# A change to a kernel

A Trainium2 kernel in raw Bass. Each change is traced through the code before it is run; then its result is given, and at the end why.

## The inputs

From the reference program:

~~~python
D_MODEL = 1024
BATCH = 1
SEQ = 512
DEPTH = 1
N_HEADS = 8
HEAD_DIM = 64
V_DIM = 2 * HEAD_DIM
QK_WIDTH = N_HEADS * 2 * HEAD_DIM
ATTN_WIDTH = N_HEADS * V_DIM
Q_BLOCK = 128
SSM_WIDTH = D_MODEL // 2
SSM_GROUP = 16
SSM_GROUPS = SSM_WIDTH // SSM_GROUP
SSM_STATE = 64
DT_MIN = 1e-3
DT_MAX = 1e-1
D_FF = 4 * D_MODEL
N_BUCKETS = 32
MAX_DISTANCE = 128
EPS = 1e-6
IN_WIDTH = 2 * QK_WIDTH + ATTN_WIDTH + SSM_WIDTH + 2 * D_MODEL
SPLITS = [QK_WIDTH, 2 * QK_WIDTH, 2 * QK_WIDTH + ATTN_WIDTH,
          2 * QK_WIDTH + ATTN_WIDTH + SSM_WIDTH,
          2 * QK_WIDTH + ATTN_WIDTH + SSM_WIDTH + D_MODEL]
kernel_name = 'hybrid_diffattn_s5_gated_block'
~~~

The reference program's inputs, by name, type and shape:

~~~text
x: float32 [1, 512, 1024]
g_mix: float32 [1, 1024]
w_in: float32 [1, 1024, 5632]
lambda_q1: float32 [1, 64]
lambda_k1: float32 [1, 64]
lambda_q2: float32 [1, 64]
lambda_k2: float32 [1, 64]
subln_g: float32 [1, 128]
rel_bias: float32 [32, 8]
ssm_a_re: float32 [1, 32, 64]
ssm_a_im: float32 [1, 32, 64]
ssm_log_dt: float32 [1, 32]
ssm_b_re: float32 [1, 32, 64, 16]
ssm_b_im: float32 [1, 32, 64, 16]
ssm_c_re: float32 [1, 32, 16, 64]
ssm_c_im: float32 [1, 32, 16, 64]
ssm_d: float32 [1, 512]
w_glu: float32 [1, 512, 2048]
w_out: float32 [1, 1024, 1024]
g_mlp: float32 [1, 1024]
w1: float32 [1, 1024, 4096]
w2: float32 [1, 4096, 1024]
g_final: float32 [1024]
~~~

## The kernel

This version passes the check below. Parts that the changes do not touch are left out, as marked.

~~~python
import math
from contextlib import ExitStack
import numpy as np
import concourse.bass as bass
from concourse import mybir
from concourse.alu_op_type import AluOpType as ALU
ACT = mybir.ActivationFunctionType
F32 = mybir.dt.float32
F32R = mybir.dt.float32r
P = 128
SEQ, D_MODEL = 512, 1024
N_HEADS, HEAD_DIM, V_DIM = 8, 64, 128
SSM_WIDTH, SSM_GROUP, SSM_GROUPS, SSM_STATE = 512, 16, 32, 64
# ... lines 14 to 18 left out
TOK = SEQ // P
KT = D_MODEL // P
UT = SSM_WIDTH // P
PAIRS = SSM_GROUPS // 2
CHUNK = 8
# ... lines 24 to 29 stand in the diff
U_BT, U_TAPS, U_DRIVE = 10, 13, 15
CHUNKS_FF, UPS, TILES = 4, 8, 4
PRODUCTS = 7
STEPS = UPS + 2 * PRODUCTS
N_UNITS = U_MLP + STEPS * CHUNKS_FF
A11, A12, A22, S1, S2, S3, S4 = range(7)
ORDER = (A11, A12, S2, S1, S3, S4, A22)
PLUS = 10
LAST_FF = CHUNKS_FF - 1
COL_Q, COL_K, COL_V, COL_U, COL_GA, COL_GS = 0, 1024, 2048, 3072, 3584, 4608
B_SCORE, B_WT, B_O, B_QK, B_Y, B_S, B_T = 0, 2, 3, 4, 5, 4, 4
def bucket_onehot():
    rel = SEQ - 1 - np.arange(BIAS_W)
# ... lines 43 to 48 left out
def build(nc, x, g_mix, w_in, lambda_q1, lambda_k1, lambda_q2, lambda_k2, subln_g, rel_bias,
# ... lines 50 to 61 left out
    def sem(name):
        return ctx.enter_context(nc.semaphore(name))
# ... lines 64 to 73 left out
    BT = sb("BT", [P, PAIRS, 2, P])
    UTc = sb("UTc", [P, PAIRS, P])
    CL = sb("CL", [P, 2, PAIRS, CHUNK + 1, SSM_GROUP])
    S = sb("S", [P, 2, PAIRS, CHUNKS])
    qT = sb("qT", [P, 2, SEQ])
    kT = sb("kT", [P, 2, SEQ])
    bias = sb("bias", [P, 2, SEQ])
# ... lines 81 to 88 left out
    cols = sb("cols", [P, 2 * KT + UT])
# ... lines 90 to 92 left out
    ms = sb("ms", [P, 3, 2, TOK])
    rstd = sb("rstd", [P, 3, TOK])
# ... lines 95 to 102 left out
    eps_t = sb("eps_t", [P, 1])
# ... lines 104 to 111 left out
    frow = sb("frow", [N_HEADS, BIAS_W], offset=pt + 20992)
# ... lines 113 to 138 left out
    gT_hi = sb("gT_hi", [P, UT, SEQ], F32R, offset=at["qT"])
    gT_lo = sb("gT_lo", [P, UT, SEQ], F32R, offset=at["bias"])
    zt = sb("zt", [P, 2, SEQ], offset=at["Pm"] + 4096)
    x2 = sb("x2", [P, TOK, D_MODEL], offset=at["BT"])
# ... lines 143 to 145 left out
    fa_hi = sb("fa_hi", [P, 7, TILES, 256], F32R, offset=at["mixA"])
    fa_lo = sb("fa_lo", [P, 7, TILES, 256], F32R, offset=at["S"])
    fr = sb("fr", [P, 2, SEQ], offset=at["mixA"] + 28672)
    diag = sb("diag", [P, TOK, P], offset=at["mixA"] + 28672)
    ones = sb("ones", [P, P], offset=at["mixA"] + 28672 + 2048)
    fs = sb("fs", [P, 2, 2, SEQ], offset=at["CL"])
    gfin = sb("gfin", [P, D_MODEL], offset=at["CL"] + 8192)
    fsum = sb("fsum", [P, 4, 256], offset=at["CL"] + 12288)
    whole = sb("whole", [P, 2, SEQ], offset=at["CL"] + 12288)
    junk = sb("junk", [P, 512], offset=at["wT"])
    rows_rstd = sb("rows_rstd", [P, SEQ], offset=at["wT"] + 2048)
    ps = ctx.enter_context(nc.psum_tensor("ps", [P, 8, 512], F32))
    g1_col, g2_col, d_col = cols[:, 0:KT], cols[:, KT:2 * KT], cols[:, 2 * KT:2 * KT + UT]
# ... lines 159 to 170 stand in the diff
    raw_in = [sem(f"raw_in{i}") for i in range(RING)]
    w_hi_done = sem("w_hi_done"); w_lo_done = sem("w_lo_done"); unit_used = sem("unit_used")
    ident_set = sem("ident_set"); tiles_set = sem("tiles_set")
    x_squared = sem("x_squared"); x_sq = sem("x_sq"); ms_sum = sem("ms_sum")
    scale_ready = sem("scale_ready"); x_rt = sem("x_rt"); x_rstd = sem("x_rstd"); x_scaled = sem("x_scaled")
    turned = sem("turned"); hT_hi_done = sem("hT_hi_done"); hT_lo_done = sem("hT_lo_done")
    u_ready = sem("u_ready"); u_copied = sem("u_copied")
    nat_ready = sem("nat_ready"); nat_copied = sem("nat_copied"); nat_added = sem("nat_added")
    gates_done = sem("gates_done"); zt_used = sem("zt_used")
    cols_turned = sem("cols_turned"); cols_copied = sem("cols_copied")
    prep = sem("prep"); lam_dots = sem("lam_dots"); args_ready = sem("args_ready")
    prm_ready = sem("prm_ready"); prm_copied = sem("prm_copied"); prep_act = sem("prep_act")
    prm_turned = sem("prm_turned")
    bb_done = sem("bb_done"); bb_spread = sem("bb_spread"); spread_set = sem("spread_set"); c_turned = sem("c_turned"); c_packed = sem("c_packed")
    u_stored = sem("u_stored"); u_loaded = sem("u_loaded"); u_paired = sem("u_paired"); ut_turned = sem("ut_turned"); ut_copied = sem("ut_copied")
    BL_done = sem("BL_done"); bt_turned = sem("bt_turned"); bt_copied = sem("bt_copied"); CL_done = sem("CL_done")
    taps_mm = sem("taps_mm"); taps_set = sem("taps_set"); taps_stored = sem("taps_stored"); toep_in = sem("toep_in")
    drive_mm = sem("drive_mm"); drive_read = sem("drive_read"); states_done = sem("states_done")
    CL_kept = sem("CL_kept"); CL_crossed = sem("CL_crossed"); S_turned = sem("S_turned")
    y_mm = sem("y_mm"); y_copied = sem("y_copied"); y_stored = sem("y_stored"); y_loaded = sem("y_loaded"); y_ordered = sem("y_ordered")
    y_turned = sem("y_turned"); gelu_done = sem("gelu_done")
# ... lines 192 to 205 left out
    def unit_source(u):
# ... lines 207 to 219 left out
        if u < U_MLP:
            return row_unit(w_out, 256 * ((u - U_OUT) % 4), 512 * ((u - U_OUT) // 4))
    NATS = 3 * 12
# ... lines 223 to 234 left out
    B11, B12, B22, B21 = (raw_pair(m) for m in range(4))
    def raw_landed(eng, c, m, down):
        if m < RING:
            eng.wait_ge(raw_in[m], 16 * (U_MLP // RING + 2 * c + down + 1))
        else:
# ... lines 240 to 259 stand in the diff
        if c < 2:
            return U_V + 4 * c + 3
        if c < 4:
            return U_GA + 4 * (c - 2) + 3
        if c < 6:
# ... lines 265 to 282 left out
    def wait_rows(eng, c, t):
        if t < TOK - 1:
            eng.wait_ge(nat_ready, (TOK - 1) * c + t + 1)
        else:
            eng.wait_ge(unit_used, last_unit(c) + 1)
    def slot_units(n):
        h, i = n // TOK, n % TOK
        if i % 2 == 0 and h < N_HEADS - 1:
# ... lines 291 to 293 left out
    def _(sp):
        for t in range(TOK):
            sp.dma_start(mixA[:, t, :], x[0, P * t:P * t + P, :]).then_inc(x_in[t], 16)
        def load_raw(u):
            if u >= RING:
                sp.wait_ge(w_lo_done, u - RING + 1)
            dst = raw[:, u % RING, :]
            src = unit_source(u)
            sp.dma_start(dst.rearrange("p (k n) -> p k n", k=src.shape[1]), src).then_inc(raw_in[u % RING], 16)
        def load_bias(h):
            if h >= 2:
                sp.wait_ge(score_read, 2 * TOK * (h - 1))
# ... lines 306 to 313 stand in the diff
                         (ssm_a_re[0].rearrange("(i two) s -> i (two s)", two=2), prm[:, 0, :]),
                         (ssm_a_im[0].rearrange("(i two) s -> i (two s)", two=2), prm[:, 1, :])):
            sp.dma_start(dst, src).then_inc(prm_in, 16)
        for src, dst in ((bass.AP(subln_g.tensor, 0, [[0, P], [1, V_DIM]]), gsub[:, :]),
                         (bass.AP(lambda_q1.tensor, 0, [[0, P], [1, HEAD_DIM]]), lamv[:, 0, 0, :]),
                         (bass.AP(lambda_k1.tensor, 0, [[0, P], [1, HEAD_DIM]]), lamv[:, 0, 1, :]),
                         (bass.AP(lambda_q2.tensor, 0, [[0, P], [1, HEAD_DIM]]), lamv[:, 1, 0, :]),
                         (bass.AP(lambda_k2.tensor, 0, [[0, P], [1, HEAD_DIM]]), lamv[:, 1, 1, :]),
# ... lines 322 to 328 left out
            sp.dma_start(dst, src).then_inc(consts_in, 16)
        def load_u():
            sp.wait_ge(u_stored, 16)
            for g2 in range(2):
                src = bass.AP(u_dram.tensor, 256 * g2, [[CHUNK * SSM_WIDTH, CHUNKS], [SSM_WIDTH, CHUNK], [1, 256]])
# ... lines 334 to 338 left out
        def load_toep():
# ... lines 340 to 342 left out
            for t in range(CHUNK):
                src = bass.AP(taps_dram.tensor, SSM_GROUP * (CHUNK - 1 - t),
                              [[row, SSM_GROUP], [SSM_GROUP * row, SSM_GROUPS], [1, P]])
                sp.dma_start(toep[SSM_GROUP * t:SSM_GROUP * t + SSM_GROUP, :, :], src).then_inc(toep_in, 16)
        def cross_cl():
            sp.wait_ge(CL_done, 2)
            sp.dma_start(CLx[64:128, 0, :, :], CL[0:64, 1, :, 1:CHUNK + 1, :].rearrange("p i t h -> p i (t h)")).then_inc(CL_crossed, 16)
            sp.dma_start(CLx[0:64, 1, :, :], CL[64:128, 0, :, 1:CHUNK + 1, :].rearrange("p i t h -> p i (t h)")).then_inc(CL_crossed, 16)
        def turn_states():
            sp.wait_ge(states_done, 2)
            for g2 in range(2):
                for ri in range(2):
                    sp.dma_start(Sx[64 * ri:64 * ri + 64, g2, :, :], S[64 * g2:64 * g2 + 64, ri, :, :]).then_inc(S_turned, 16)
        def move_y():
            sp.wait_ge(y_copied, UT)
            for g2 in range(2):
                dst = bass.AP(y_dram.tensor, 256 * g2, [[CHUNK * SSM_WIDTH, CHUNKS], [SSM_WIDTH, CHUNK], [1, 256]])
                src = y_sb[64 * g2:64 * g2 + 64, :, :, :].rearrange("p t i h -> p t (i h)")
                sp.dma_start(dst, src).then_inc(y_stored, 16)
        def load_y():
            sp.wait_ge(y_stored, 32)
# ... lines 364 to 372 stand in the diff
            if u == U_QK:
                load_bias(0)
                load_bias(1)
            if u == U_QK + 1:
# ... lines 377 to 383 left out
            if U_QK + 6 <= u < U_QK + 6 + 2 * (N_HEADS - 2) and u % 2 == 0:
                load_bias((u - U_QK - 6) // 2 + 2)
            if u == U_OUT:
                sp.wait_ge(y_mm, UT)
                for t in range(TOK):
                    sp.dma_start(x2[:, t, :], x[0, P * t:P * t + P, :]).then_inc(x_again, 16)
                sp.dma_start(gfin[:, :], bass.AP(g_final.tensor, 0, [[0, P], [1, D_MODEL]])).then_inc(gfin_in, 16)
        def load_block(m, src):
            landed = raw_in[m] if m < RING else raw2_in[m - RING]
            sp.dma_start(raw_slot(m).rearrange("p (k n) -> p k n", k=src.shape[1]), src).then_inc(landed, 16)
        for c in range(CHUNKS_FF):
            for n in range(UPS):
                if c == 0 and n < RING:
                    sp.wait_ge(w_lo_done, U_MLP + n - RING + 1)
                elif c == 0:
                    sp.wait_ge(y_turned, UT)
                else:
                    sp.wait_ge(w_sum, 4 * c)
                    sp.wait_ge(w_lo_done, product_unit(c - 1, (2, 4, 5, 6)[n // 2], n % 2) + 1)
                load_block(n, up_source(c, n))
            for m in range(UPS):
# ... lines 405 to 415 stand in the diff
    def last_half(t):
        return 1 if t < 2 else 0
    def half_cols(t, which):
        h = last_half(t) if which else 1 - last_half(t)
        return slice(512 * h, 512 * h + 512)
    def gain_rows(eng, mult, t, done):
        eng.wait_ge(plus_done, PLUS * LAST_FF + 7 + t)
        mult(xg[:, t, :], x2[:, t, half_cols(t, 1)], gfin[:, half_cols(t, 1)], ALU.mult).then_inc(done, 1)
    @block.gpsimd
    def _(pool):
        nc.gpsimd.memset(ident[:, :], 0.0).then_inc(ident_set, 1)
        nc.gpsimd.memset(eps_t[:, :], EPS).then_inc(tiles_set, 1)
# ... lines 428 to 433 left out
        for u in range(U_V):
# ... lines 435 to 441 left out
        pool.wait_ge(u_loaded, 32)
        nc.gpsimd.tensor_copy(u_pairs[:, :, :, :], u_nat[:, :, :, :].rearrange("p t i h -> p i t h")).then_inc(u_paired, 1)
        pool.wait_ge(y_loaded, 16)
        for t in range(TOK):
# ... lines 446 to 455 stand in the diff
        def col(src):
            return src.rearrange("(k p) -> k p", p=P)
        act.wait_ge(tiles_set, 2)
        nc.scalar.activation(osq[:, 0:1], eps_t[:, :], ACT.Sqrt)
        for src, dst in ((col(g_mix[0]), cols_nat[0:KT, :]), (col(g_mlp[0]), cols_nat[KT:2 * KT, :]),
                         (col(ssm_d[0]), cols_nat[2 * KT:, :])):
            act.dma_start(dst, src).then_inc(cols_in, 16)
        for t in range(TOK):
            act.wait_ge(x_in[t], 16)
            nc.scalar.activation(V[:, t, :], mixA[:, t, :], ACT.Square,
                                 accum_out=ms[:, 0, 0, t:t + 1]).then_inc(x_squared, 1)
            act.wait_ge(x_squared, t + 1)
            nc.scalar.activation(ms[:, 0, 1, t:t + 1], ms[:, 0, 0, t:t + 1], ACT.Sqrt, bias=eps_t[:, :],
                                 scale=1.0 / D_MODEL).then_inc(x_rt, 1)
        act.wait_ge(cols_turned, 1)
        nc.scalar.activation(cols[:, :], ps[:, turn_bank(0, KT - 1), 0:2 * KT + UT],
                             ACT.Identity).then_inc(cols_copied, 1)
# ... lines 473 to 489 left out
        for u in range(U_SSM, U_V):
# ... lines 491 to 498 left out
            if u == 2:
                act.wait_ge(args_ready, 3)
                nc.scalar.activation(prm[:, 6, :], prm[:, 8, :], ACT.Sin).then_inc(prep_act, 1)
                nc.scalar.activation(prm[:, 5, :], prm[:, 9, :], ACT.Sin, bias=halfpi[0:PAIRS, :],
                                     scale=-1.0).then_inc(prep_act, 1)
# ... lines 504 to 513 left out
        def copy_c():
            for ri in range(2):
                act.wait_ge(c_turned, ri + 1)
                for g2 in range(2):
                    rows = slice(64 * g2, 64 * g2 + 64)
                    src = ps[rows, 4 + ri, :].rearrange("p (t j g h) -> p (t j) g h", t=UT, g=2, h=SSM_GROUP)
                    nc.scalar.activation(c_pk[rows, ri, :, :], src[:, :, g2, :], ACT.Identity).then_inc(c_packed, 1)
        def copy_ut():
            for n in range(UT):
                act.wait_ge(ut_turned, n + 1)
                nc.scalar.activation(UTc[:, 4 * n:4 * n + 4, :].rearrange("p i c -> p (i c)"),
                                     ps[:, ut_bank(n), :], ACT.Identity).then_inc(ut_copied, 1)
        def keep_cl():
            act.wait_ge(CL_done, 2)
            for g2 in range(2):
                rows = slice(64 * g2, 64 * g2 + 64)
                nc.scalar.activation(CLx[rows, g2, :, :], CL[rows, g2, :, 1:CHUNK + 1, :].rearrange("p i t h -> p i (t h)"),
                                     ACT.Identity).then_inc(CL_kept, 1)
        def copy_bt(ri):
            for n in range(UT):
                act.wait_ge(bt_turned, UT * ri + n + 1)
                nc.scalar.activation(BT[:, 4 * n:4 * n + 4, ri, :],
                                     ps[:, B_S + n, :].rearrange("p (i s) -> p i s", i=4),
                                     ACT.Identity).then_inc(bt_copied, 1)
        for u in range(U_V, U_QK):
            split_hi(u + 2)
# ... lines 540 to 546 stand in the diff
            if u == U_BT + 1:
                copy_bt(0)
            if u == U_BT + 2:
                copy_bt(1)
            if u == U_BT + 3:
                keep_cl()
            if last:
                for t in range(TOK):
                    wait_rows(act, c, t)
                    if c < 2:
                        nc.scalar.activation(V[:, t, 512 * c:512 * c + 512], ps[:, t, :],
                                             ACT.Identity).then_inc(nat_copied, 1)
                    else:
                        if c == 2:
                            act.wait_ge(bt_turned, 2 * UT)
                        nc.scalar.activation(mixA[:, t, 512 * (c - 2):512 * (c - 1)], ps[:, t, :], ACT.Tanh,
                                             scale=0.5).then_inc(nat_copied, 1)
        def copy_qk(v):
# ... lines 565 to 572 left out
            nc.scalar.activation(dst, ps[:, qk_bank(v), :], ACT.Identity,
                                 scale=(HEAD_DIM ** -0.5 if v % 2 == 0 else 1.0)).then_inc(qk_copied, 1)
        def exps(n):
            L = P * (n % TOK + 1)
            act.wait_ge(nmax_ready, n + 1)
            for m in range(2):
                nc.scalar.activation(Pm[:, n % 2, m, 0:L], Pm[:, n % 2, m, 0:L], ACT.Exp,
                                     bias=nmx[:, n % 2, m:m + 1],
# ... lines 581 to 592 left out
        def square_o(h):
            act.wait_ge(pv_done, TOK * (h + 1))
            for i in range(TOK):
# ... lines 596 to 598 left out
                nc.scalar.activation(osq[:, :], ps[:, B_O, P * i:P * i + P], ACT.Square,
                                     scale=rinv[:, n % 8, 0:1],
                                     accum_out=ssq[:, i, h:h + 1]).then_inc(o_squared, 1)
        def gate_tanh(c, t):
            wait_rows(act, c, t)
            nc.scalar.activation(mixS[:, t, 512 * (c - 4):512 * (c - 3)], ps[:, gate_bank(c, t), :], ACT.Tanh,
                                 scale=0.5).then_inc(nat_copied, 1)
# ... lines 606 to 627 left out
        nc.scalar.activation(ssq[:, :, :], ssq[:, :, :], ACT.Sqrt, bias=eps_t[:, :],
                             scale=1.0 / V_DIM).then_inc(rsub_step, 1)
# ... lines 630 to 662 left out
        def row_stats(g, slot, half, t, before):
            if before:
                act.wait_ge(x_sq, before)
            nc.scalar.activation(junk[:, :], x2[:, t, 512 * half:512 * half + 512], ACT.Square,
                                 accum_out=ms[:, g, slot, t:t + 1]).then_inc(x_sq, 1)
        act.wait_ge(nat_added, 3 * TOK)
        for t in range(TOK):
            row_stats(1, 0, 0, t, t)
# ... lines 671 to 673 left out
        for t in range(TOK):
            row_stats(1, 1, 1, t, TOK + t)
        def step_hi(g, src):
            act.wait_ge(unit_used, U_MLP + g - RING + 1)
            nc.scalar.activation(w_hi[:, g % RING, :], src, ACT.Identity).then_inc(w_hi_done, 1)
        def up_hi(c, n):
            if c < CHUNKS_FF:
                raw_landed(act, c, n, 0)
                step_hi(STEPS * c + n, raw_slot(n))
        def product_hi(c, j, i):
            if j in (0, 1, 5):
                raw_landed(act, c, (0, 6, None, None, None, 4)[j] + i, 1)
            else:
                act.wait_ge(w_sum, 4 * c + {2: 3, 3: 1, 4: 2, 6: 4}[j])
            step_hi(STEPS * c + UPS + 2 * j + i, product_raw(j, i))
        def square_f(c, n):
            q = TILES * c + n // 2
            act.wait_ge(f_relu, UPS * c + n + 1)
            if q >= 2:
                act.wait_ge(f_lo_done, 3 * (q - 1))
            nc.scalar.activation(fs[:, q % 2, n % 2, :], fr[:, n % 2, :], ACT.Square).then_inc(f_sq, 1)
        def f_hi(c, n):
            q, b = n // 2, (n // 2) % 2
            act.wait_ge(f_sq, UPS * c + n + 1)
            if n % 2 == 0:
                out, src = fa_hi[:, A11, q, :], fs[:, b, 0, 0:256]
            else:
                out, src = fa_hi[:, A12:A22 + 1, q, :], fs[:, b, 1, :].rearrange("p (a t) -> p a t", a=2)
            nc.scalar.activation(out, src, ACT.Identity).then_inc(f_hi_done, 1)
        def sums_hi(c, q):
            act.wait_ge(f_sum, 4 * (TILES * c + q + 1))
            nc.scalar.activation(fa_hi[:, S1:S4 + 1, q, :], fsum[:, :, :], ACT.Identity).then_inc(f_hi_done, 1)
        up_hi(0, 2)
        act.wait_ge(x_sq, 2 * TOK)
        act.wait_ge(ms_sum, 1)
        nc.scalar.activation(ms[:, 1, 1, :], ms[:, 1, 1, :], ACT.Sqrt, bias=eps_t[:, :],
                             scale=1.0 / D_MODEL).then_inc(x_rt, 1)
        up_hi(0, 3)
        act.wait_ge(rstd_spread, 1)
# ... lines 713 to 719 stand in the diff
            act.wait_ge(plus_done, PLUS * LAST_FF + 7 + t)
            row_stats(2, 1, last_half(t), t, 3 * TOK + t)
            act.wait_ge(x_sq, 3 * TOK + t + 1)
            act.wait_ge(x_rt, TOK + 2)
            nc.scalar.activation(ms[:, 2, 1, t:t + 1], ms[:, 2, 1, t:t + 1], ACT.Sqrt,
                                 bias=ms[:, 2, 0, t:t + 1], scale=1.0 / D_MODEL).then_inc(x_rt, 1)
        for c in range(CHUNKS_FF):
            for n in range(UPS):
                if n + 2 < UPS:
                    if c or n >= 2:
                        up_hi(c, n + 2)
                else:
                    product_hi(c, 0, n + 2 - UPS)
# ... lines 733 to 739 left out
            for j in range(PRODUCTS):
                if j == 0:
                    product_hi(c, 1, 0)
                    square_f(c, UPS - 1)
                    f_hi(c, UPS - 1)
                    product_hi(c, 1, 1)
                    sums_hi(c, TILES - 1)
# ... lines 747 to 769 stand in the diff
        steps = [0]
        def link(ins):
            steps[0] += 1
            ins.then_inc(prep, 1)
        def settle():
            dve.wait_ge(prep, steps[0])
        TT, TS, STT = nc.vector.tensor_tensor, nc.vector.tensor_scalar, nc.vector.scalar_tensor_tensor
        def turn_lo(g, k, gain):
            dve.wait_ge(hT_hi_done, KT * g + k + 1)
            src, hi = ps[:, turn_bank(g, k), :], hT_hi[:, k, :].bitcast(F32)
            if gain is None:
                ins = TT(hT_lo[:, k, :], src, hi, ALU.subtract)
            else:
                ins = STT(out=hT_lo[:, k, :], in0=src, scalar=gain[:, k:k + 1], in1=hi,
                          op0=ALU.mult, op1=ALU.subtract)
            ins.then_inc(hT_lo_done, 1)
        for t in range(TOK):
            dve.wait_ge(x_rt, t + 1)
            nc.vector.reciprocal(rstd[:, 0, t:t + 1], ms[:, 0, 1, t:t + 1]).then_inc(x_rstd, 1)
            dve.wait_ge(x_rstd, t + 1)
            TS(mixA[:, t, :], mixA[:, t, :], rstd[:, 0, t:t + 1], None, ALU.mult).then_inc(x_scaled, 1)
# ... lines 791 to 831 left out
        link(STT(out=prow(RED), in0=prow(TURNS), scalar=-C1, in1=prow(TH), op0=ALU.mult, op1=ALU.add))
        settle()
        link(STT(out=prow(RED), in0=prow(TURNS), scalar=-C2, in1=prow(RED), op0=ALU.mult, op1=ALU.add))
        settle()
        link(STT(out=prow(RED), in0=prow(TURNS), scalar=-C3, in1=prow(RED), op0=ALU.mult, op1=ALU.add))
# ... lines 837 to 839 left out
        STT(out=prow(ABS), in0=prow(RED), scalar=-1.0, in1=prow(RED), op0=ALU.mult,
            op1=ALU.max).then_inc(args_ready, 1)
# ... lines 842 to 928 left out
        for ri in range(2):
            for g2 in range(2):
                rows, cols = slice(64 * g2, 64 * g2 + 64), slice(16 * g2, 16 * g2 + 16)
# ... lines 932 to 950 left out
        STT(out=CL[:, 1, :, :, :], in0=CL[:, 1, :, :, :], scalar=-1.0, in1=cl_t[:, :, :, :],
            op0=ALU.mult, op1=ALU.subtract).then_inc(CL_done, 2)
# ... lines 953 to 1015 left out
        for k, (src, e) in enumerate(((in_re, er), (in_im, ei), (in_im, er), (in_re, ei))):
# ... lines 1017 to 1038 left out
        TT(S[:, 1, :, 1:], chunks(t[1]), chunks(t[3]), ALU.add).then_inc(states_done, 1)
        def gate_a(c):
            for t in range(TOK):
                dve.wait_ge(nat_copied, TOK * (2 + c) + t + 1)
                g = mixA[:, t, 512 * c:512 * c + 512].rearrange("p (h v) -> p h v", v=V_DIM)
                STT(out=g, in0=g, scalar=1.0, in1=gsub[:, :].unsqueeze(1).to_broadcast([P, 4, V_DIM]),
                    op0=ALU.add, op1=ALU.mult).then_inc(gates_done, 1)
        split_lo_to(U_QK + 2)
        gate_a(0)
        split_lo_to(U_QK + 3)
        gate_a(1)
        split_lo_to(U_QK + 4)
        def pre(n):
# ... lines 1052 to 1058 stand in the diff
                nc.vector.tensor_tensor_reduce(
                    out=Pm[:, n % 2, m, 0:L], in0=ps[:, B_SCORE + m, 0:L],
                    in1=bias[:, h % 2, SEQ - L:SEQ], scale=1.0, scalar=-3e38,
                    op0=ALU.add, op1=ALU.max, accum_out=mx[:, n % 2, m:m + 1]).then_inc(score_read, 1)
            dve.wait_ge(score_read, 2 * n + 2)
            TS(nmx[:, n % 2, :], mx[:, n % 2, :], -1.0, None, ALU.mult).then_inc(nmax_ready, 1)
        def post(n):
# ... lines 1066 to 1069 left out
            STT(out=cfac[:, n % 2, :], in0=rinv[:, n % 8, 1:2], scalar=sums[:, n % 2, 0:1], in1=nlam[:, 0:1],
                op0=ALU.mult, op1=ALU.mult).then_inc(att_step, 1)
            dve.wait_ge(att_step, 3 * n + 2)
            STT(out=Pm[:, n % 2, 0, 0:L], in0=Pm[:, n % 2, 1, 0:L], scalar=cfac[:, n % 2, :],
                in1=Pm[:, n % 2, 0, 0:L], op0=ALU.mult, op1=ALU.add).then_inc(att_step, 1)
# ... lines 1075 to 1105 left out
        for half in range(2):
            cols = slice(512 * half, 512 * half + 512)
# ... lines 1108 to 1140 left out
        def add_chunk(c, index):
            for t in range(TOK):
                wait_rows(dve, c, t)
                cols = slice(512 * (c % 2), 512 * (c % 2) + 512)
                TT(x2[:, t, cols], x2[:, t, cols], ps[:, t, :], ALU.add).then_inc(nat_added, 1)
# ... lines 1146 to 1153 left out
            turn_lo(2, k, g2_col)
        def step_lo(g, src):
            dve.wait_ge(w_hi_done, U_MLP + g + 1)
            TT(w_lo[:, g % RING, :], src, w_hi[:, g % RING, :].bitcast(F32), ALU.subtract).then_inc(w_lo_done, 1)
        def up_lo(c, n):
            if c < CHUNKS_FF:
                step_lo(STEPS * c + n, raw_slot(n))
        def product_lo(c, j, i):
            step_lo(STEPS * c + UPS + 2 * j + i, product_raw(j, i))
        def relu_f(c, n):
            dve.wait_ge(unit_used, up_unit(c, n) + 1)
            dve.wait_ge(f_sq, max(0, UPS * c + n - 1))
            STT(out=fr[:, n % 2, :], in0=ps[:, up_bank(c, n), :], scalar=0.0, in1=rows_rstd[:, :],
                op0=ALU.max, op1=ALU.mult).then_inc(f_relu, 1)
        def f_lo(c, n):
            q, b = n // 2, (n // 2) % 2
            if n % 2 == 0:
                op, src = slice(A11, A11 + 1), fs[:, b, 0:1, 0:256]
            else:
                op, src = slice(A12, A22 + 1), fs[:, b, 1, :].rearrange("p (a t) -> p a t", a=2)
            dve.wait_ge(f_hi_done, 3 * (TILES * c + q) + n % 2 + 1)
            TT(fa_lo[:, op, q, :], src, fa_hi[:, op, q, :].bitcast(F32), ALU.subtract).then_inc(f_lo_done, 1)
        def sums_f(c, q):
            b, done = q % 2, 4 * (TILES * c + q)
            a11, a21, a12, a22 = (fs[:, b, x, 256 * t:256 * t + 256] for x, t in ((0, 0), (0, 1), (1, 0), (1, 1)))
            s1, s2, s3, s4 = (fsum[:, k, :] for k in range(4))
            dve.wait_ge(f_sq, UPS * c + 2 * q + 2)
            dve.wait_ge(f_lo_done, 3 * (TILES * c + q))
            TT(s1, a21, a22, ALU.add).then_inc(f_sum, 1)
            TT(s3, a11, a21, ALU.subtract).then_inc(f_sum, 1)
            dve.wait_ge(f_sum, done + 1)
            TT(s2, s1, a11, ALU.subtract).then_inc(f_sum, 1)
            dve.wait_ge(f_sum, done + 3)
# ... lines 1187 to 1195 left out
        def sum_t3(c):
            for m in (4, 5):
                raw_landed(dve, c, m, 1)
            dve.wait_ge(w_sum, 4 * c + 1)
            TT(B12, B22, B12, ALU.subtract).then_inc(w_sum, 1)
        def sum_t2(c):
            dve.wait_ge(w_sum, 4 * c + 2)
            dve.wait_ge(w_lo_done, product_unit(c, 0, 1) + 1)
            TT(B11, B12, B11, ALU.add).then_inc(w_sum, 1)
        def sum_t4(c):
            dve.wait_ge(w_sum, 4 * c + 3)
            dve.wait_ge(w_lo_done, product_unit(c, 1, 1) + 1)
            TT(B21, B21, B11, ALU.subtract).then_inc(w_sum, 1)
        def plus(c, j, t, row, side, before):
            product_done(dve, c, j, t)
            dve.wait_ge(plus_done, max(0, before))
            cols = slice(512 * side, 512 * side + 512)
            TT(x2[:, row, cols], x2[:, row, cols], ps[:, product_bank(c, j, t), :], ALU.add).then_inc(plus_done, 1)
        def plus_p2(c):
            for t in range(2):
                plus(c, 1, t, t, 0, PLUS * (c - 1) + 1 + t)
        def plus_p5(c):
# ... lines 1218 to 1269 stand in the diff
                dve.wait_ge(rows_gained, 1)
            else:
                dve.wait_ge(last_gained, 1)
            TS(x2[:, t, half_cols(t, 1)], xg[:, t, :], rstd[:, 2, t:t + 1], None, ALU.mult).then_inc(out_ready_hi, 1)
        up_lo(0, 2)
        dve.wait_ge(x_sq, 2 * TOK)
        TT(ms[:, 1, 1, :], ms[:, 1, 0, :], ms[:, 1, 1, :], ALU.add).then_inc(ms_sum, 1)
# ... lines 1277 to 1279 left out
        dve.wait_ge(x_rt, TOK + 1)
        nc.vector.reciprocal(rstd2[:, :], ms[:, 1, 1, :]).then_inc(scale_ready, 1)
# ... lines 1282 to 1287 left out
        for c in range(CHUNKS_FF):
            for n in range(UPS):
# ... lines 1290 to 1297 left out
                else:
                    product_lo(c, 0, n + 2 - UPS)
# ... lines 1300 to 1313 left out
                    sum_t2(c)
            relu_f(c, UPS - 1)
            product_lo(c, 1, 0)
            f_lo(c, UPS - 1)
            product_lo(c, 1, 1)
# ... lines 1319 to 1327 stand in the diff
                        up_lo(c + 1, i)
# ... lines 1329 to 1354 stand in the diff
    @block.tensor
    def _(pe):
        def mm3(dst, a_hi, a_lo, b_hi, b_lo, start, stop):
            nc.tensor.matmul(dst, a_hi, b_hi, start=start, stop=False)
# ... lines 1359 to 1669 left out
        def up(c, n):
# ... lines 1671 to 1680 left out
            for k in range(KT):
                if c == 0 and n == 0:
                    if k == 4:
                        turn(2, range(4, 8), x2, nat_added, 4 * TOK)
# ... lines 1685 to 1689 left out
        def product(c, j):
            op = ORDER[j]
            pe.wait_ge(f_lo_done, 3 * TILES * c + (10, 11, 12, 12, 12, 12, 12)[j])
            for t in range(2):
                bank, rows = product_bank(c, j, t), slice(P * t, P * t + P)
                if c == 0 and j in (0, 2, 4):
                    if j == 0:
                        pe.wait_ge(f_relu, 3 + t)
                    elif j == 2:
                        pe.wait_ge(rows_rstd_set, 1)
                    else:
                        pe.wait_ge(hT_lo_done, 2 * KT + t + 1)
                if j == 1:
# ... lines 1703 to 1714 stand in the diff
                        pe.wait_ge(w_lo_done, u + 1)
                    for k2 in range(2):
                        q, w = 2 * i + k2, slice(512 * k2, 512 * k2 + 512)
                        ends = j in (1, 3, 5, 6) or c == LAST_FF
                        begins = q == 0 and (j in (1, 3, 5, 6) or c == 0)
                        mm = mm3(ps[:, bank, :], fa_hi[:, op, q, rows], fa_lo[:, op, q, rows],
                                 w_hi[:, u % RING, w], w_lo[:, u % RING, w], begins, ends and q == TILES - 1)
                    if t == 1:
                        unit_done(mm)
                if t == 0:
                    mm.then_inc(nat_ready, 1)
        for c in range(CHUNKS_FF):
            for n in range(UPS):
                up(c, n)
# ... lines 1729 to 1735 stand in the diff
        'w_glu', 'w_out', 'g_mlp', 'w1', 'w2', 'g_final']
def kernel(**inputs):
    import concourse.bacc as bacc
    from concourse.bass_utils import run_bass_kernel_spmd
    nc = bacc.Bacc("TRN2", target_bir_lowering=False, num_devices=1)
# ... lines 1741 to 1743 left out
    for name, a in given.items():
        arrays[f"in_{name}"] = a
        ap = nc.dram_tensor(f"in_{name}", a.shape, mybir.dt.from_np(a.dtype), kind="ExternalInput").ap()
        args.append(ap[0] if name in ("w_in", "w_glu", "w_out", "w1", "w2") else ap)
    out = nc.dram_tensor("out", (1, SEQ, D_MODEL), F32, kind="ExternalOutput").ap()
# ... lines 1749 to 1751 left out
~~~

## The check

Each version is built for the chip and then run in the instruction-level simulator with its race detector on. The run must end, and the outputs must be finite and agree with the reference within bounds. A version can fail by a data race, a semaphore race, a deadlock, NaN or inf, wrong values, a read of memory that it has not written, or a refusal by the build. The simulator fills memory that was never written with NaN and refuses most reads of bytes that still belong to an earlier tile. The race detector takes semaphore waits and drains, with what follows from them, as order. Queue order serves between TensorE's matmuls and transposes, except in the row-tile case below; on another engine it does not order a compute instruction's write after an earlier compute instruction's read, whatever the distance. It also counts as data races, when nothing orders them, two engines on one PSUM bank and 32-partition quadrant, reads included; two matmuls from different row tiles of one tiling mode into one bank and quadrant; and two Pool instructions in which different Q7 cores both read or both write the same 16 partitions, the cores being counted from each operand's start partition. A wait on an engine's compute instruction covers its earlier compute instructions. Most reads of SBUF or PSUM bytes last written under another tensor's name are refused, padding included.

## Change 1, to the kernel above

~~~diff
--- before.py
+++ after.py
@@ -24,6 +24,7 @@
 CHUNKS = SEQ // CHUNK
 TAPS = 2 * CHUNK - 1
 BIAS_W = 640
+SKEW = 32
 BLOCKS = N_HEADS * TOK
 RING = 4
 U_SSM, U_V, U_GA, U_QK, U_GS, U_GLU, U_OUT, U_MLP = 0, 4, 12, 20, 36, 44, 52, 60
@@ -159,12 +160,13 @@
     u_dram = nc.dram_tensor("u_dram", [SEQ, SSM_WIDTH], F32, kind="Internal").ap()
     y_dram = nc.dram_tensor("y_dram", [SEQ, SSM_WIDTH], F32, kind="Internal").ap()
     taps_dram = nc.dram_tensor("taps_dram", [SSM_WIDTH, TAPS * SSM_GROUP], F32, kind="Internal").ap()
-    frow_dram = nc.dram_tensor("frow_dram", [N_HEADS, P, BIAS_W], F32, kind="Internal").ap()
+    frow_dram = nc.dram_tensor("frow_dram", [N_HEADS, SKEW, BIAS_W], F32, kind="Internal").ap()
     x_in = [sem(f"x_in{t}") for t in range(TOK)]; cols_in = sem("cols_in"); x_again = sem("x_again")
     out_stored = sem("out_stored")
     raw2_in = [sem(f"raw2_in{i}") for i in range(RING)]
     diag_set = sem("diag_set"); rstd_spread = sem("rstd_spread"); rows_rstd_set = sem("rows_rstd_set")
-    f_sum = sem("f_sum"); w_sum = sem("w_sum"); plus_done = sem("plus_done"); joined = sem("joined"); out_rows = sem("out_rows"); whole_set = sem("whole_set")
+    f_sum = sem("f_sum"); w_sum = sem("w_sum"); plus_done = sem("plus_done"); whole_set = sem("whole_set"); p1_joined = sem("p1_joined"); p6_joined = sem("p6_joined")
+    c12_joined = sem("c12_joined"); p7_joined = sem("p7_joined"); c22_joined = sem("c22_joined"); c21_joined = sem("c21_joined")
     consts_in = sem("consts_in"); prm_in = sem("prm_in"); gfin_in = sem("gfin_in")
     frow_out = sem("frow_out"); frow_done = sem("frow_done"); frow_mm = sem("frow_mm")
     bias_in = [sem(f"bias_in{i}") for i in range(2)]
@@ -240,20 +242,22 @@
             eng.wait_ge(raw2_in[m - RING], 16 * (2 * c + down + 1))
     def up_unit(c, n):
         return U_MLP + STEPS * c + n
+    def turn_of(c, j):
+        return 7 - j if c == LAST_FF and j in (3, 4) else j
     def product_unit(c, j, i):
-        return U_MLP + STEPS * c + UPS + 2 * j + i
+        return U_MLP + STEPS * c + UPS + 2 * turn_of(c, j) + i
     def product_raw(j, i):
         return (raw_slot(i), raw_slot(6 + i), raw_slot(i), T1_w[:, i, :], raw_slot(2 + i), raw_slot(4 + i),
                 raw_slot(6 + i))[j]
     def up_bank(c, n):
         return (6, 7, 0, 1, 6, 7, 6, 7)[n] if c == 0 else 6 + n % 2
     def product_bank(c, j, t):
-        if c == LAST_FF and j == 6:
-            return t
+        if c == LAST_FF and j >= 5:
+            return 2 * (j - 5) + t
         return (0, 6, 2, 6, 4, 6, 6)[j] + t
     def product_done(eng, c, j, t):
         if t == 0:
-            eng.wait_ge(nat_ready, NATS + PRODUCTS * c + j + 1)
+            eng.wait_ge(nat_ready, NATS + PRODUCTS * c + turn_of(c, j) + 1)
         else:
             eng.wait_ge(unit_used, product_unit(c, j, 1) + 1)
     def last_unit(c):
@@ -306,8 +310,9 @@
             else:
                 sp.wait_ge(taps_mm, 1)
                 sp.wait_ge(frow_done, 16)
-            src = bass.AP(frow_dram.tensor, h * P * BIAS_W + P - 1, [[BIAS_W - 1, P], [1, SEQ]])
-            sp.dma_start(bias[:, h % 2, :], src).then_inc(bias_in[h % 2], 16)
+            for p0 in range(0, P, SKEW):
+                src = bass.AP(frow_dram.tensor, h * SKEW * BIAS_W + P - 1 - p0, [[BIAS_W - 1, SKEW], [1, SEQ]])
+                sp.dma_start(bias[p0:p0 + SKEW, h % 2, :], src).then_inc(bias_in[h % 2], 16)
         for u in range(RING):
             load_raw(u)
         for src, dst in ((ssm_log_dt[0].rearrange("(i two) -> i two", two=2), dtt[:, 0, :]),
@@ -364,9 +369,9 @@
             sp.dma_start(y_nat[:, :, :], y_dram.rearrange("(t p) n -> p t n", p=P)).then_inc(y_loaded, 16)
         for u in range(RING, U_MLP):
             load_raw(u)
-            if u == U_V + 4:
+            if u == U_V + 5:
                 load_u()
-            if u == U_DRIVE:
+            if u == U_DRIVE + 1:
                 cross_cl()
             if u == U_QK - 1:
                 store_taps()
@@ -405,11 +410,8 @@
                 sp.wait_ge(w_lo_done, up_unit(c, m) + 1)
                 load_block(m, down_source(c, m))
         for t in range(TOK):
-            if t < 2:
-                sp.wait_ge(out_rows, 2 * t + 2)
-            else:
-                sp.wait_ge(out_ready, t - 1)
-                sp.wait_ge(out_ready_hi, t - 1)
+            sp.wait_ge(out_ready, t + 1)
+            sp.wait_ge(out_ready_hi, t + 1)
             sp.dma_start(out[0, P * t:P * t + P, :], x2[:, t, :]).then_inc(out_stored, 16)
         sp.wait_ge(out_stored, 16 * TOK)
     N_PRM, N_CONST, N_COLS = 3, 13, 3
@@ -446,10 +448,19 @@
             nc.gpsimd.tensor_copy(y_rows[:, t, :, :, :].rearrange("p i g h -> p g i h"),
                                   y_nat[:, t, :].rearrange("p (g i h) -> p g i h", g=2, i=PAIRS)).then_inc(y_ordered, 1)
         pool.wait_ge(gfin_in, 16)
-        for t in range(2, TOK):
+        def gain_first(t):
             pool.wait_ge(x_sq, 2 * TOK + t + 1)
             nc.gpsimd.tensor_tensor(x2[:, t, half_cols(t, 0)], x2[:, t, half_cols(t, 0)], gfin[:, half_cols(t, 0)],
                                     ALU.mult).then_inc(gained, 1)
+        for t in range(2):
+            gain_first(t)
+        for t in range(2):
+            pool.wait_ge(p7_joined, t + 1)
+            pool.wait_ge(plus_done, PLUS * (LAST_FF - 1) + 9 + t)
+            nc.gpsimd.tensor_tensor(x2[:, 2 + t, 0:512], x2[:, 2 + t, 0:512], whole[:, t, :],
+                                    ALU.add).then_inc(c21_joined, 1)
+        for t in range(2, TOK):
+            gain_first(t)
         gain_rows(pool, nc.gpsimd.tensor_tensor, 2, rows_gained)
     @block.scalar
     def _(act):
@@ -540,7 +551,7 @@
             c, last = (u - U_V) // 4, (u - U_V) % 4 == 3
             if u == U_V + 2:
                 act.wait_ge(frow_out, 2)
-                act.dma_start(frow_dram, frow[:, :].unsqueeze(1).to_broadcast([N_HEADS, P, BIAS_W])).then_inc(frow_done, 16)
+                act.dma_start(frow_dram, frow[:, :].unsqueeze(1).to_broadcast([N_HEADS, SKEW, BIAS_W])).then_inc(frow_done, 16)
                 copy_c()
             if u == U_V + 4:
                 copy_ut()
@@ -713,7 +724,7 @@
         nc.scalar.activation(rows_rstd[:, :], ps[:, 2, :], ACT.Identity).then_inc(rows_rstd_set, 1)
         def scale_out(t):
             act.wait_ge(x_rstd, TOK + t + 1)
-            act.wait_ge(gained, t - 1)
+            act.wait_ge(gained, t + 1)
             nc.scalar.activation(x2[:, t, half_cols(t, 0)], x2[:, t, half_cols(t, 0)], ACT.Identity,
                                  scale=rstd[:, 2, t:t + 1]).then_inc(out_ready, 1)
         def last_stats(t):
@@ -747,23 +758,32 @@
                     continue
                 for i in range(2):
                     if j + 1 < PRODUCTS:
-                        product_hi(c, j + 1, i)
+                        product_hi(c, turn_of(c, j + 1), i)
                     else:
                         up_hi(c + 1, i)
+                if c == LAST_FF and j == 2:
+                    act.wait_ge(f_lo_done, 3 * TILES * CHUNKS_FF)
+                    for t in range(2):
+                        product_done(act, c, 0, t)
+                        nc.scalar.activation(whole[:, t, :], ps[:, t, :], ACT.Identity).then_inc(whole_set, 1)
                 if c == LAST_FF and j == 4:
-                    act.wait_ge(joined, 2)
+                    act.wait_ge(p1_joined, 2)
                     for t in range(2):
                         row_stats(2, 0, 0, t, 2 * TOK + t)
-        for t in range(2, TOK):
-            act.wait_ge(joined, 6 + 3 * (t - 2) + 3)
-            row_stats(2, 0, 1, t, 2 * TOK + t)
-        act.wait_ge(x_sq, 3 * TOK)
-        nc.scalar.activation(ms[:, 2, 0, :], ms[:, 2, 0, :], ACT.Identity, bias=eps_t[:, :],
-                             scale=1.0 / D_MODEL).then_inc(x_rt, 1)
-        for t in range(TOK):
-            last_stats(t)
-            if t == 3:
-                scale_out(2)
+                if c == LAST_FF and j == 5:
+                    for t in range(2, TOK):
+                        act.wait_ge(plus_done, PLUS * LAST_FF + 1 + t)
+                        row_stats(2, 0, 1, t, 2 * TOK + t)
+                    act.wait_ge(x_sq, 3 * TOK)
+                    nc.scalar.activation(ms[:, 2, 0, :], ms[:, 2, 0, :], ACT.Identity, bias=eps_t[:, :],
+                                         scale=1.0 / D_MODEL).then_inc(x_rt, 1)
+        last_stats(0)
+        last_stats(1)
+        scale_out(0)
+        last_stats(2)
+        scale_out(1)
+        scale_out(2)
+        last_stats(3)
         scale_out(3)
     @block.vector
     def _(dve):
@@ -1052,7 +1072,7 @@
             h, i = n // TOK, n % TOK
             L = P * (i + 1)
             dve.wait_ge(score_ready, n + 1)
-            dve.wait_ge(bias_in[h % 2], 16 * (h // 2 + 1))
+            dve.wait_ge(bias_in[h % 2], 16 * (P // SKEW) * (h // 2 + 1))
             if n >= 2:
                 dve.wait_ge(wT_ready, n - 1)
             for m in range(2):
@@ -1218,52 +1238,48 @@
             for t in range(2):
                 plus(c, 3, t, t, 1, PLUS * (c - 1) + 7 + t)
                 plus(c, 3, t, 2 + t, 1, PLUS * (c - 1) + 4 + 2 * t)
+        def last_p5(side):
+            for t in range(2):
+                dve.wait_ge(c12_joined if side == 0 else c22_joined, t + 1)
+                plus(LAST_FF, 3, t, 2 * side + t, 1, 0)
         def plus_p3(c, t):
-            if c == LAST_FF:
-                dve.wait_ge(joined, 5 + t)
-            plus(c, 5, t, t, 1, PLUS * c + 3 + 2 * t)
+            plus(c, 5, t, t, 1, PLUS * c + (5 + t if c == LAST_FF else 3 + 2 * t))
         def plus_p4(c, t):
             if c == LAST_FF:
-                dve.wait_ge(joined, 8 + 3 * t)
+                dve.wait_ge(c21_joined, t + 1)
             plus(c, 6, t, 2 + t, 0, PLUS * (c - 1) + 9 + t)
-        def join(out, a, b):
-            TT(out, a, b, ALU.add).then_inc(joined, 1)
         def join_p1():
             for t in range(2):
                 product_done(dve, LAST_FF, 0, t)
                 dve.wait_ge(plus_done, PLUS * LAST_FF + 1 + t)
-                join(x2[:, t, 0:512], x2[:, t, 0:512], ps[:, t, :])
+                TT(x2[:, t, 0:512], x2[:, t, 0:512], ps[:, t, :], ALU.add).then_inc(p1_joined, 1)
         def join_p6():
             for t in range(2):
-                dve.wait_ge(f_lo_done, 3 * TILES * CHUNKS_FF)
                 product_done(dve, LAST_FF, 2, t)
-                nc.vector.tensor_copy(whole[:, t, :], ps[:, t, :]).then_inc(whole_set, 1)
+                dve.wait_ge(whole_set, t + 1)
+                TT(whole[:, t, :], whole[:, t, :], ps[:, 2 + t, :], ALU.add).then_inc(p6_joined, 1)
             for t in range(2):
-                dve.wait_ge(whole_set, t + 1)
-                join(whole[:, t, :], whole[:, t, :], ps[:, 2 + t, :])
-            for t in range(2):
-                dve.wait_ge(joined, 3 + t)
-                dve.wait_ge(plus_done, PLUS * LAST_FF + 3 + 2 * t)
-                join(x2[:, t, 512:1024], x2[:, t, 512:1024], whole[:, t, :])
+                dve.wait_ge(p6_joined, t + 1)
+                dve.wait_ge(plus_done, PLUS * (LAST_FF - 1) + 7 + t)
+                TT(x2[:, t, 512:1024], x2[:, t, 512:1024], whole[:, t, :], ALU.add).then_inc(c12_joined, 1)
         def join_p7():
             for t in range(2):
                 product_done(dve, LAST_FF, 4, t)
-                dve.wait_ge(joined, 5 + t)
-                join(whole[:, t, :], whole[:, t, :], ps[:, 4 + t, :])
-                dve.wait_ge(joined, 7 + 3 * t)
-                dve.wait_ge(plus_done, PLUS * LAST_FF + 4 + 2 * t)
-                join(x2[:, 2 + t, 0:512], x2[:, 2 + t, 0:512], whole[:, t, :])
-                join(x2[:, 2 + t, 512:1024], x2[:, 2 + t, 512:1024], whole[:, t, :])
+                dve.wait_ge(c12_joined, t + 1)
+                TT(whole[:, t, :], whole[:, t, :], ps[:, 4 + t, :], ALU.add).then_inc(p7_joined, 1)
+            for t in range(2):
+                dve.wait_ge(p7_joined, t + 1)
+                dve.wait_ge(plus_done, PLUS * (LAST_FF - 1) + 4 + 2 * t)
+                TT(x2[:, 2 + t, 512:1024], x2[:, 2 + t, 512:1024], whole[:, t, :], ALU.add).then_inc(c22_joined, 1)
         def row_rstd(t):
             dve.wait_ge(x_rt, TOK + 2 + t + 1)
             nc.vector.reciprocal(rstd[:, 2, t:t + 1], ms[:, 2, 1, t:t + 1]).then_inc(x_rstd, 1)
             dve.wait_ge(x_rstd, TOK + t + 1)
         def finish_row(t):
             row_rstd(t)
-            for which in range(2):
-                cols = half_cols(t, which)
-                STT(out=x2[:, t, cols], in0=x2[:, t, cols], scalar=rstd[:, 2, t:t + 1], in1=gfin[:, cols],
-                    op0=ALU.mult, op1=ALU.mult).then_inc(out_rows, 1)
+            cols = half_cols(t, 1)
+            STT(out=x2[:, t, cols], in0=x2[:, t, cols], scalar=rstd[:, 2, t:t + 1], in1=gfin[:, cols],
+                op0=ALU.mult, op1=ALU.mult).then_inc(out_ready_hi, 1)
         def norm_out(t):
             row_rstd(t)
             if t < TOK - 1:
@@ -1319,9 +1335,11 @@
             sums_f(c, TILES - 1)
             sums_lo(c, TILES - 1)
             for j in range(1, PRODUCTS):
+                if c == LAST_FF and j == 5:
+                    last_p5(1)
                 for i in range(2):
                     if j + 1 < PRODUCTS:
-                        product_lo(c, j + 1, i)
+                        product_lo(c, turn_of(c, j + 1), i)
                     else:
                         if i == 0 and c < LAST_FF:
                             plus_p3(c, 1)
@@ -1329,26 +1347,28 @@
                 if j == 2:
                     plus_p2(c)
                     sum_t4(c)
-                if j == 3 and c == LAST_FF:
-                    join_p1()
-                if j == 4:
-                    plus_p5(c)
-                    if c == LAST_FF:
+                if c < LAST_FF:
+                    if j == 4:
+                        plus_p5(c)
+                    if j == 5:
+                        plus_p3(c, 0)
+                    if j == 6:
+                        plus_p4(c, 0)
+                else:
+                    if j == 3:
+                        join_p1()
                         join_p6()
-                if j == 5:
-                    if c == LAST_FF:
+                    if j == 4:
                         join_p7()
-                    else:
-                        plus_p3(c, 0)
-                if j == 6 and c < LAST_FF:
-                    plus_p4(c, 0)
+                    if j == 5:
+                        last_p5(0)
         for t in range(2):
             plus_p3(LAST_FF, t)
         dve.wait_ge(gfin_in, 16)
+        plus_p4(LAST_FF, 0)
         for t in range(2):
             finish_row(t)
-        for t in range(2):
-            plus_p4(LAST_FF, t)
+        plus_p4(LAST_FF, 1)
         gain_rows(dve, TT, TOK - 1, last_gained)
         for t in range(2, TOK):
             norm_out(t)
@@ -1703,12 +1723,15 @@
                     pe.wait_ge(f_relu, UPS * c + 7 + t)
                 elif j == 3:
                     pe.wait_ge(plus_done, PLUS * c + 1 + t)
+                elif j == 5 and c < LAST_FF:
+                    pe.wait_ge(plus_done, PLUS * c + 4 + 2 * t)
                 elif j == 5:
-                    pe.wait_ge(plus_done, PLUS * c + 4 + 2 * t)
+                    pe.wait_ge(p1_joined, t + 1)
+                    pe.wait_ge(whole_set, t + 1)
                 elif j == 6 and c < LAST_FF:
                     pe.wait_ge(plus_done, PLUS * c + 7 + t)
                 elif j == 6:
-                    pe.wait_ge(joined, 3 + t)
+                    pe.wait_ge(p6_joined, t + 1)
                 for i in range(2):
                     u = product_unit(c, j, i)
                     if t == 0:
@@ -1729,7 +1752,7 @@
                 if c == 0 and n == 1:
                     spread_rstd()
             for j in range(PRODUCTS):
-                product(c, j)
+                product(c, turn_of(c, j))
     ctx.close()
 _INS = ['x', 'g_mix', 'w_in', 'lambda_q1', 'lambda_k1', 'lambda_q2', 'lambda_k2', 'subln_g', 'rel_bias',
         'ssm_a_re', 'ssm_a_im', 'ssm_log_dt', 'ssm_b_re', 'ssm_b_im', 'ssm_c_re', 'ssm_c_im', 'ssm_d',
~~~

### Trace

1. Hunks in order.
 - SKEW = 32 is added.
 - `frow_dram` shrinks to SKEW rows per head. `joined` and `out_rows` give way to `p1_joined`, `p6_joined`, `c12_joined`, `p7_joined`, `c22_joined` and `c21_joined`.
 - `turn_of` swaps products 3 and 4 in the last chunk. `product_unit` and `product_done` use it. `product_bank` gives products 5 and 6 banks 0-1 and 2-3 in the last chunk.
 - `load_bias` makes four 32-partition DMAs.
 - `load_u` and `cross_cl` are issued one unit later.
 - The output stores wait on `out_ready` and `out_ready_hi` for every row.
 - Pool gains rows 0 and 1, adds `whole` into x2 rows 2 and 3 (columns 0:512), then gains rows 2 and 3.
 - ACT: the `frow_dram` store shrinks, `scale_out` waits `gained` t+1, `product_hi` is called with `turn_of(c, j + 1)`, ACT copies banks 0-1 into `whole`, and the statistics move.
 - DVE: the `bias_in` target, `last_p5`, the joins, `finish_row`, and `product_lo` called with `turn_of(c, j + 1)`.
 - PE: waits for products 5 and 6, and `product(c, turn_of(c, j))`.

2. Bias. The source address of partition p0+q is 639q + 127 - p0 past h*32*640, which is row q at column 127-p0-q. The lowest column is 127-96-31 = 0 and the highest is 127+511 = 638 < 640. The four loads give 4*16 = 64 per head, and the wait is `16 * (P // SKEW) * (h // 2 + 1)` = 64 for the first use, 128 for the second. The full total of all the DMAs on the slot is asked for, so partial completions cannot meet it. This closes.

3. Banks in the last chunk. Product 5 writes banks 0 and 1 after `p1_joined` t+1 and `whole_set` t+1, the two readers of product 0's bank t. Product 6 writes banks 2 and 3 after `p6_joined` t+1, the reader of product 2. Product 3 writes banks 6 and 7 after `plus_done` 30+1+t, the `plus_p2` read. No bank is overwritten early.

4. plus_done in the last chunk. The order is `plus_p2` 31, 32; `last_p5(1)` 33, 34; `last_p5(0)` 35, 36; `plus_p3` 37, 38; `plus_p4` 39, 40. ACT waits 33 and 34 for rows 2 and 3, and `plus_p3` waits 35+t. `last_stats(t)` waits 37+t. These agree.

5. `whole` and Pool. ACT writes `whole` after `f_lo_done` 144, DVE adds after `whole_set`, then `p6_joined`, `c12_joined`, `p7_joined` order each rewrite and each read. Pool reads it after `p7_joined` and adds into x2 row 2+t, columns 0:512, after `plus_done` 29+t, the last write to them in chunk 2. `plus_p4` waits `c21_joined`. The lines of `sums_lo`, which must tie ACT's earlier read of `fsum` to `f_lo_done`, are left out.

6. Output rows. Row 0: Pool gains columns 0:512 after x_sq 9, ACT scales them after `gained` 1, and DVE finishes 512:1024. Both semaphores then count 1 to 4 in row order. Closed.

7. The reorder and the weight ring. PE reads `w_hi[:, u % RING, w]` with `u = product_unit(c, j, i)` after `pe.wait_ge(w_lo_done, u + 1)`. For c = 3, STEPS*c + UPS = 66 + 8 = 74, so the units are 134 + 2*position + i. Product 4 now has position 3: units 140, 141, slots 0, 1. Product 3 has position 4: units 142, 143, slots 2, 3.
 Do the producers use the same slots? `product_hi` ends in `step_hi(STEPS * c + UPS + 2 * j + i, product_raw(j, i))` and `product_lo` in `step_lo(STEPS * c + UPS + 2 * j + i, product_raw(j, i))`. Neither line is in the diff. They receive j = 4 at position 3, so g = 82, 83 and slots 82 % 4 = 2, 83 % 4 = 3. For product 3 at position 4, g = 80, 81 and slots 0, 1. The producers and the reader disagree for both products.

8. Does this stall? At j = 2 ACT calls `product_hi(3, 4, 0)`: it waits `unit_used` 60+82-4+1 = 139, met when product 2 has used unit 138. Then i = 1 waits 140. `w_hi_done` reaches 142. DVE's `product_lo(3, 4, 0)` waits `w_hi_done` 60+82+1 = 143, and i = 1 waits 144. ACT goes on: its `whole` copies need only product 0 and `f_lo_done`. At j = 3 it calls `product_hi(3, 3, i)` with g = 80, 81, waiting `unit_used` 137, 138, already met, and reaches 143, 144. DVE proceeds and `w_lo_done` becomes 141, 142. PE starts unit 140. ACT's next, g = 84, waits `unit_used` 141, which unit 140 supplies. There is no cycle here.

9. Race on w_lo. PE's unit 140 reads `w_lo` slot 0, unit 141 slot 1, for both t. After `product_lo(3, 4, i)` DVE performs `plus_p2` and `sum_t4`, which wait on product 1 and earlier low splits. At j = 3 it calls `product_lo(3, 3, 0)`: g = 80, wait `w_hi_done` 60+80+1 = 141, long met. It writes `w_lo[:, 0, :]`. Nothing in this chain waits for `unit_used` 141. The usual protection is ACT's `unit_used` wait passed on through `w_hi_done`; here ACT's wait for g = 80 was only 137. So the DVE write of slot 0 and PE's read of slot 0 for unit 140 are unordered, and likewise slot 1 against unit 141. PE's wait of `w_lo_done` 141 is already met by the earlier increment, so it does not place the read after this write either.

10. w_hi by contrast: PE's `w_lo_done` 141 follows DVE's wait for 143, so ACT's write of slot 0 for g = 80 is before the read. That read is ordered but holds product 3's weights, while `w_lo` slot 0 holds either product 1's or product 3's low part. The values of products 3 and 4 would be wrong too.

11. Weighing. The slot disagreement is certain. It gives wrong sums at the end, but before any comparison it leaves DVE writes to `w_lo` slots 0 and 1 with no order against TensorE reads, on every schedule. The bias, bank, `plus_done` and output counts close. The forecast is a data race on `w_lo` in the last chunk, with wrong values behind it.

Verdict before the run: it fails with a data race (chance of passing: 4 in 100).

### Result

The version failed with a data race.

~~~text
RaceCondition: Single-core race (core 0)
WRITE(w_lo_54) without proper synchronization with prior op READ(w_lo_54) which is PE instruction #3350, but this WRITE is only synchronized with PE instructions through #3348.
Prior Instruction I-7557 :  PE Matmult out=[dt.float32@ps_set+2048:[[4096, 128], [1, 512]]] in=[dt.float32r@w_lo_54_set:[[4096, 128], [1, 512]], dt.float32r@fa_hi_129_set+5120:[[7168, 128], [1, 128]]] start_tensor_calc=False stop_tensor_calc=False tile_size=(128, 128) tile_position=(0, 0) 
Current Instruction I-3520 : DVE TensorTensor wait:S[w_hi_done]>=141 out=[dt.float32r@w_lo_54_set:[[4096, 128], [1, 1024]]] in=[dt.float32@T1_w_127_set:[[2048, 128], [1, 1024]], dt.float32@w_hi_53_set:[[4096, 128], [1, 1024]]] op=AluOpType.subtract  update:S[w_lo_done]++1
Prior Instruction Traceback:
  File
~~~

## Trying a fix

Step 9 found it: the write waiting `w_hi_done` 141 from `T1_w` is `product_lo(3, 3, 0)`; the read of `w_lo` into `ps` offset 2048, bank 4, is product 4's unit 140. The traceback is cut. Both producers need `turn_of`, as `product_unit` has.

~~~diff
--- before.py
+++ after.py
@@ -697,5 +697,5 @@
             else:
                 act.wait_ge(w_sum, 4 * c + {2: 3, 3: 1, 4: 2, 6: 4}[j])
-            step_hi(STEPS * c + UPS + 2 * j + i, product_raw(j, i))
+            step_hi(STEPS * c + UPS + 2 * turn_of(c, j) + i, product_raw(j, i))
         def square_f(c, n):
             q = TILES * c + n // 2
@@ -1180,5 +1180,5 @@
                 step_lo(STEPS * c + n, raw_slot(n))
         def product_lo(c, j, i):
-            step_lo(STEPS * c + UPS + 2 * j + i, product_raw(j, i))
+            step_lo(STEPS * c + UPS + 2 * turn_of(c, j) + i, product_raw(j, i))
         def relu_f(c, n):
             dve.wait_ge(unit_used, up_unit(c, n) + 1)
~~~

Product 4 now takes g = 80, 81 and product 3 takes 82, 83, so slots, counts and `unit_used` waits agree with units 140 to 143. DVE's wait for `w_hi_done` 143 also follows ACT's `whole` copies, so `join_p1` does not meet them on banks 0 and 1. The waits show no cycle. What could remain is a fault in left-out lines, such as where `xg` lies or how `sums_lo` protects `fsum`. A pass is likely. Chance of passing: 86 in 100.

The patched version passed the check.

The pass confirms that the race is gone and that no fault of the check lay behind it. The patch cures the fault: each producer now fills the slot that TensorE reads, with the reordering kept and no wait added. It gives up no part of the change, and the printed code shows no other place to mend. The one run did not test the two hunks separately, and the patched version was not run on a chip.

## Why change 1 failed

The deciding rule is the check's: a write needs order after another engine's read of the same bytes, by semaphore waits or drains and what follows from them. Before the change the order of products was the order of j, so the producers' formula and `product_unit` agreed, and each refill waited through ACT for the slot's previous use.

A chip would be harmed too: by the code `w_hi` slot 0 holds product 3's weights when product 4 reads it, and the Trainium skill's architecture overview calls unsynchronised access a real hazard (not run).

The trace in hindsight. Steps 7 and 9 decided it, and both hold.

Step 5 is false in "after `f_lo_done` 144": `3 * TILES * CHUNKS_FF` is 3 * 4 * 4 = 48. Nothing in the finding rests on it.

Step 5 also left the `fsum` reads open, since the lines of `sums_lo` are left out. The patched version keeps those lines, and its pass shows the check meets no fault there.

The wrong values of step 10 follow from the code but were not reached by the failing run. The patched version does not have them, because producer and reader now agree on the slot.

To carry over. When a change reorders steps that share a ring, recompute the slot and the wait target in every producer and consumer, including helpers the diff leaves alone that still derive the position from the old index.
